# A change to a kernel

A Trainium2 kernel in Tile for eight cores. Each change is traced through the code before it is run; then its result is given, and at the end why.

## The inputs

From the reference program:

~~~python
D_MODEL = 2048
BATCH = 1
SEQ = 256
DEPTH = 1
GRID_W = 64
CTX_LEN = 256
GLA_HEADS = 4
GLA_DK = 128
GLA_DV = 256
GLA_KEY_WIDTH = GLA_HEADS * GLA_DK
GLA_VAL_WIDTH = GLA_HEADS * GLA_DV
GATE_RANK = 16
GATE_TAU = 16.0
CHUNK = 64
FOURIER_GROUPS = 4
FOURIER_GROUP_DIM = 256
FOURIER_WIDTH = FOURIER_GROUPS * FOURIER_GROUP_DIM
N_BRANCHES = 2
D_FF = 4 * D_MODEL
N_MOD = 6
EPS = 1e-6
POS_TEMP = 10000.0
IN_SPLIT_WIDTHS = (GLA_KEY_WIDTH, GLA_KEY_WIDTH, GLA_VAL_WIDTH, GLA_VAL_WIDTH,
                   GATE_RANK, GATE_RANK, FOURIER_WIDTH, N_BRANCHES * D_MODEL)
IN_WIDTH = (2 * GLA_KEY_WIDTH + 2 * GLA_VAL_WIDTH + 2 * GATE_RANK
            + FOURIER_WIDTH + N_BRANCHES * D_MODEL)
kernel_name = "hybrid_fnet_gla_dit_block"
_drawn_inputs = setup_float32
def setup_float32(seed: int = 0) -> dict:
    key = jax.random.key(0)
    ks = jax.random.split(key, 24)
    nrm = lambda k, shape, s: jax.random.normal(k, shape, jnp.float32) * s
    L = DEPTH
    return {
        "x": nrm(ks[0], (BATCH, SEQ, D_MODEL), 1.0),
        "c": nrm(ks[1], (BATCH, D_MODEL), 1.0),
        "ctx": nrm(ks[2], (BATCH, CTX_LEN, D_MODEL), 1.0),
        "c_ctx": nrm(ks[3], (D_MODEL,), 1.0),
        "w_mod": nrm(ks[4], (L, D_MODEL, N_MOD * D_MODEL), 0.5 * D_MODEL ** -0.5),
        "b_mod": nrm(ks[5], (L, N_MOD * D_MODEL), 0.02),
        "norm1_g": 1.0 + nrm(ks[6], (L, D_MODEL), 0.05),
        "norm2_g": 1.0 + nrm(ks[7], (L, D_MODEL), 0.05),
        "w_in": nrm(ks[8], (L, D_MODEL, IN_WIDTH), D_MODEL ** -0.5),
        "w_lr_f": nrm(ks[9], (L, GATE_RANK, GLA_KEY_WIDTH), GATE_RANK ** -0.5),
        "b_lr_f": nrm(ks[10], (L, GLA_KEY_WIDTH), 0.1),
        "w_lr_b": nrm(ks[11], (L, GATE_RANK, GLA_KEY_WIDTH), GATE_RANK ** -0.5),
        "b_lr_b": nrm(ks[12], (L, GLA_KEY_WIDTH), 0.1),
        "gla_norm_g": 1.0 + nrm(ks[13], (L, GLA_DV), 0.05),
        "w_fourier_out": nrm(ks[14], (L, FOURIER_WIDTH, D_MODEL), FOURIER_WIDTH ** -0.5),
        "w_gla_out": nrm(ks[15], (L, GLA_VAL_WIDTH, D_MODEL), GLA_VAL_WIDTH ** -0.5),
        "w_out": nrm(ks[16], (L, D_MODEL, D_MODEL), D_MODEL ** -0.5),
        "w_mlp_in": nrm(ks[17], (L, D_MODEL, D_FF), D_MODEL ** -0.5),
        "w_mlp_out": nrm(ks[18], (L, D_FF, D_MODEL), D_FF ** -0.5),
        "final_norm_g": 1.0 + nrm(ks[19], (D_MODEL,), 0.05),
    }
def setup_float32(seed=0):
    import zlib
    import numpy as np
    out = dict(_drawn_inputs(seed))
    spreads = {}
    factors = {'ctx': 4.508,
     'c_ctx': 6.736,
     'norm1_g': 4.215,
     'norm2_g': 2.803,
     'b_lr_f': 8.0,
     'b_lr_b': 8.0,
     'gla_norm_g': 8.0}
    for name, (base, spread) in spreads.items():
        noise = np.random.default_rng([zlib.crc32(name.encode()), seed]).standard_normal(out[name].shape)
        drawn = base * np.exp(spread * noise) if base else spread * noise
        out[name] = __import__('jax').numpy.asarray(drawn.astype(out[name].dtype))
    for name, factor in factors.items():
        out[name] = (out[name] * factor).astype(out[name].dtype)
    return out
def setup_inputs():
    return {k: jnp.asarray(v).astype(jnp.bfloat16) for k, v in setup_float32(0).items()}
~~~

## The kernel

This version passes the check below. Parts that the changes do not touch are left out, as marked.

~~~python
import numpy as np
import ml_dtypes
from concourse import mybir
import concourse.bass as bass
G8 = [list(range(8))]
A8 = ("core_a", "core_b", "hbm")
BF = mybir.dt.bfloat16
F32 = mybir.dt.float32
ALU = mybir.AluOpType
ACTF = mybir.ActivationFunctionType
EPS = 1e-6
DEPTH = 4
def input_shard_spec():
    return {
        "ctx": (None, A8, None),
        "norm1_g": (None, A8),
        "norm2_g": (None, A8),
        "w_lr_f": (None, None, ("core_a", "core_b")),
        "w_lr_b": (None, None, ("core_a", "core_b")),
        "b_lr_f": (None, ("core_a", "core_b")),
        "b_lr_b": (None, ("core_a", "core_b")),
        "gla_norm_g": (None, "hbm"),
# ... lines 23 to 27 left out
    }
def _bf(a):
    return np.ascontiguousarray(np.asarray(a, np.float32).astype(ml_dtypes.bfloat16))
def _pos():
    n, d, gw = 256, 2048, 64
    row = np.repeat(np.arange(n // gw, dtype=np.float32), gw)
    col = np.tile(np.arange(gw, dtype=np.float32), n // gw)
    qd = d // 4
    om = (1.0 / (10000.0 ** (np.arange(qd, dtype=np.float32) / qd))).astype(np.float32)
    er, ec = row[:, None] * om[None], col[:, None] * om[None]
    return np.concatenate([np.sin(er), np.cos(er), np.sin(ec), np.cos(ec)], -1).astype(np.float32)
def _tables():
    pos = _pos()
    posa = pos
    post = np.zeros((8, 128, 2, 256), np.float32)
    for r in range(8):
        for j in range(2):
            c0 = r * 256 + j * 128
            post[r, :, j, :] = pos[:, c0:c0 + 128].T
    t = np.arange(256)
    th = 2 * np.pi * np.outer(t, t) / 256
    C, S = np.cos(th) / 16, np.sin(th) / 16
    cs = np.concatenate([C, S], 1).reshape(2, 128, 512).transpose(1, 0, 2)
    cd = np.zeros((8, 128, 2, 2, 128), np.float32)
    for r in range(8):
        j = r % 2
        for dt in range(2):
            cd[r, :, dt, 0, :] = C[dt * 128:(dt + 1) * 128, j * 128:(j + 1) * 128]
            cd[r, :, dt, 1, :] = -S[dt * 128:(dt + 1) * 128, j * 128:(j + 1) * 128]
    p = np.arange(128)
    ident = np.eye(128)
    s_, t_ = p[:, None], p[None, :]
    mf = (s_ <= t_).astype(np.float32)
    mb = (s_ >= t_).astype(np.float32)
    selp = np.zeros((128, 136), np.float32)
    selx = np.zeros((128, 128), np.float32)
    for q in range(128):
        rr, pp = q // 16, q % 16
        selp[q, 8 + 8 * pp] = 1
        selx[q, 8 * pp + rr] = 1
    rows = np.zeros((16, 17, 128), np.float32)
    rows[:8, 16, :] = (np.arange(8)[:, None] == (p % 8)[None, :])
    for r in range(16):
        rows[r, r, :] = 1
    consts = np.concatenate([ident, selp, selx, mf, mb], 1)
    pair = (p[:, None] // 2 == p[None, :] // 2) / 2048.0
    grp8 = (p[:, None] // 8 == p[None, :] // 8) / 2048.0
    consts32 = np.concatenate([pair, grp8, ident], 1).astype(np.float32)
    phead = np.zeros((8, 128, 2, 8), np.float32)
    for r in range(8):
        h = r // 2
        phead[r, :, :, 2 * h:2 * h + 2] = 1.0 / 256
    return _bf(posa.reshape(8, 64, 1024)), _bf(post), _bf(cs), _bf(cd), _bf(consts), _bf(rows), consts32, phead.reshape(8, 128, 16)
def kernel(tc, ins, outs):
    nc = tc.nc
    V, A, P, T, SP = nc.vector, nc.scalar, nc.gpsimd, nc.tensor, nc.sync
    out = outs[0]
    posa_t, post_t, cs_t, cd_t, const_t, rows_t, const32_t, phead_t = _tables()
    posa_d = nc.inline_tensor(posa_t, name="tb_posa")
    post_d = nc.inline_tensor(post_t, name="tb_post")
    cs_d = nc.inline_tensor(cs_t, name="tb_cs")
    cd_d = nc.inline_tensor(cd_t, name="tb_cd")
    const_d = nc.inline_tensor(const_t, name="tb_const")
    rows_d = nc.inline_tensor(rows_t, name="tb_rows")
    const32_d = nc.inline_tensor(const32_t, name="tb_constf")
    phead_d = nc.inline_tensor(phead_t, name="tb_phead")
    pid = SP.partition_id()
    r = SP.snap(pid)
    hd = SP.snap(pid // 2)
    ra = A.partition_id()
    mm = T.matmul
    def kp(ap):
        return ap.rearrange("(k p) n -> p k n", p=128)
    def after(d, i):
        tc.add_manual_dep(d.ins, i.ins.name,
                          mybir.DependencyInfo(mybir.DependencyClass.Sync, mybir.DependencyReason.DATA),
                          reason="hold load behind exchange")
    chain = []
    def paced(d, gate=None):
        if gate is not None:
            after(d, gate)
        if len(chain) >= DEPTH:
            after(d, chain[-DEPTH])
        chain.append(d)
    win = ins["w_in"][0]
    wmod = ins["w_mod"][0]
    from contextlib import ExitStack
    with ExitStack() as es:
# ... lines 116 to 120 left out
        def big(shape=None, dt=F32):
            return psb.tile(shape or [128, 512], dt, name="big", tag="big")
        def sml(shape=None, dt=F32):
            return pss.tile(shape or [128, 512], dt, name="sml", tag="sml")
        def tl(shape, dt, name):
            return pool.tile(shape, dt, name=name)
# ... lines 127 to 130 left out
        def rsql(src, n):
            cnt[0] += 1
            y_ = tl([128, n], F32, f"rs{cnt[0]}")
            A.activation(y_[:], src, ACTF.Ln, bias=epst[:])
            A.activation(y_[:], y_[:], ACTF.Exp, scale=-0.5)
            return y_
        nhalf = tl([128, 2], F32, "nhalf")
        V.memset(nhalf[:], -0.5)
        def rsqt(src, n, scale=1.0):
            cnt[0] += 1
            y_ = tl([128, n], F32, f"rs{cnt[0]}")
            V.tensor_scalar(y_[:], src, scale, EPS, op0=ALU.mult, op1=ALU.add)
            P.tensor_tensor(y_[:], y_[:], nhalf[:, 0:n], op=ALU.pow)
            return y_
        def rsqa(src, n):
            cnt[0] += 1
            y_ = tl([128, n], F32, f"rs{cnt[0]}")
            g_ = A.activation(y_[:], src, ACTF.Sqrt, bias=epst[:])
            V.reciprocal(y_[:], y_[:])
            return y_, g_
        inp = tc.sbuf_pool(name="inp", bufs=1)
        pin = inp.__enter__()
        stgc = tc.sbuf_pool(name="stg", bufs=1)
        stg = stgc.__enter__()
        xs = stg.tile([128, 1024], BF, name="xs")
        V1 = tl([32, 128], BF, "V1")
        cst = tl([128, 648], BF, "cst")
        rws = tl([16, 17, 128], BF, "rws")
        cst32 = tl([128, 384], F32, "cst32")
        posa = stg.tile([64, 1024], BF, name="posa")
        A.dma_start(out=xs[64:128, :], in_=ins["ctx"][0].rearrange("i (h f) -> (i h) f", h=2))
        SP.dma_start(out=xs[0:64, :], in_=ins["x"][0, bass.ds(r * 32, 32), :].rearrange("i (h f) -> (i h) f", h=2))
        A.dma_start(out=posa[:], in_=posa_d[bass.ds(ra, 1)].rearrange("o p f -> p (o f)"))
        P.dma_start(out=V1[0:16, :], in_=ins["c"][0].rearrange("(k p) -> k p", p=128))
        P.dma_start(out=cst[:, 0:128], in_=const_d[:, 0:128])
        P.dma_start(out=cst32[:, 0:128], in_=const32_d[:, 0:128])
        P.dma_start(out=V1[16:32, :], in_=ins["c_ctx"].rearrange("(k p) -> k p", p=128))
        ident = cst[:, 0:128]
        selp = cst[:, 128:264]
        selx = cst[:, 264:392]
        mskf = cst[:, 392:520]
        mskb = cst[:, 520:648]
        oneh, e8 = rws, rws[0:8, 16, :]
        pair, grp8, idf = cst32[:, 0:128], cst32[:, 128:256], cst32[:, 256:384]
        wmv = wmod.rearrange("(k p) (s n) -> p k s n", p=128, s=6)
        def load_mod(s, nb=2, gate=None):
            t = wmp.tile([128, 16, 256], BF, name=f"wm{s}", tag="wm")
            for kc in range(nb):
                w_ = 16 // nb
                d = SP.dma_start(out=t[:, kc * w_:(kc + 1) * w_, :],
                                 in_=wmv[:, kc * w_:(kc + 1) * w_, s, bass.ds(r * 256, 256)])
                if gate is not None:
                    paced(d, gate)
            return t
        wm1 = load_mod(1, 4)
        wm0 = load_mod(0, 4)
        V2 = tl([32, 128], BF, "V2")
        bview = ins["b_mod"].rearrange("o (s n) -> (o s) n", s=6)
        for j in range(2):
            SP.dma_start(out=V2[j:12:2, :], in_=bview[:, bass.ds(r * 256 + j * 128, 128)])
        P.dma_start(out=V2[12:14, :], in_=ins["norm1_g"][0].rearrange("(j p) -> j p", p=128))
        P.dma_start(out=V2[14:16, :], in_=ins["norm2_g"][0].rearrange("(j p) -> j p", p=128))
        P.dma_start(out=V2[16:17, :], in_=ins["gla_norm_g"][0:1, :])
        P.dma_start(out=V2[17:18, :], in_=ins["b_lr_f"][0:1, :])
        P.dma_start(out=V2[18:19, :], in_=ins["b_lr_b"][0:1, :])
        wlr = pin.tile([128, 16, 32], BF, name="wlr")
        wvu = pin.tile([128, 16, 384], BF, name="wvu")
        wqkg = pin.tile([128, 16, 3, 128], BF, name="wqkg")
        def ld(dst, src, nb, gate=None):
            w_ = 16 // nb
            for kc in range(nb):
                paced(SP.dma_start(out=dst[:, kc * w_:(kc + 1) * w_], in_=src[:, kc * w_:(kc + 1) * w_]), gate)
        xng = stg.tile([128, 2, 8, 512], BF, name="xng")
        hT = pin.tile([128, 16, 512], BF, name="hT")
        junk = stg.tile([128, 1024], BF, name="junk")
        ssq = tl([128, 2], F32, "ssq")
        for q in range(2):
            f_ = slice(q * 512, q * 512 + 512)
            V.tensor_tensor(xs[0:64, f_], xs[0:64, f_], posa[:, f_], op=ALU.add)
            A.activation(junk[:, f_], xs[:, f_], ACTF.Square, accum_out=ssq[:, q:q + 1])
        pm = sml([128, 1])
        for q in range(2):
            mm(pm[:], pair, ssq[:, q:q + 1], start=(q == 0), stop=(q == 1))
        rstd = rsql(pm[:], 1)
        pv = sml([128, 64], BF)
        T.transpose(pv[:, 0:32], V1[:], ident[0:32, 0:32])
        cT = tl([128, 32], F32, "cT")
        V.tensor_copy(cT[:], pv[:, 0:32])
        ce = tl([128, 32], F32, "ce")
        A.activation(ce[:], cT[:], ACTF.Exp, scale=-1.0)
        V.tensor_scalar(ce[:], ce[:], 1.0, None, op0=ALU.add)
        V.reciprocal(ce[:], ce[:])
        sc = tl([128, 16, 2], BF, "sc")
        V.tensor_tensor(sc[:].rearrange("p k w -> p w k"), cT[:].rearrange("p (w k) -> p w k", w=2),
                        ce[:].rearrange("p (w k) -> p w k", w=2), op=ALU.mult)
        xn = stg.tile([128, 1024], BF, name="xn")
        xo = [tl([128, 4, 2, 64], BF, f"xo{g}") for g in range(2)]
        for g in range(2):
            V.tensor_scalar(xn[:, g * 512:(g + 1) * 512], xs[:, g * 512:(g + 1) * 512], rstd[:], None, op0=ALU.mult)
            pt = big([128, 4, 128], BF)
            for kk in range(4):
                T.transpose(pt[:, kk, :], xn[:, g * 512 + kk * 128:g * 512 + (kk + 1) * 128], ident)
            for h in range(2):
                (A.copy if h else V.tensor_copy)(
                    xo[g][:, :, h, :].rearrange("p k (w i) -> p k w i", w=2),
                    pt[:].rearrange("p k (w i h) -> p h k w i", w=2, h=2)[:, h])
        pmA = sml([128, 4, 2])
        for s, w_ in ((1, wm1), (0, wm0)):
            for k in range(16):
                for j in range(2):
                    mm(pmA[:, 2 * s + j, :], w_[:, k, j * 128:(j + 1) * 128], sc[:, k, :],
                       start=(k == 0 and s == 1 and j == 0), stop=(k == 15), skip_group_check=True)
        pv2 = sml([128, 32], BF)
        T.transpose(pv2[:, 0:19], V2[0:19, :], ident[0:19, 0:19])
        vT = tl([128, 19], F32, "vT")
        V.tensor_copy(vT[:], pv2[:, 0:19])
# ... lines 247 to 250 left out
        b1p = tl([128, 12], F32, "b1p")
        V.tensor_scalar(b1p[:], vT[:, 0:12], 1.0, None, op0=ALU.add)
        mo = tl([128, 2, 2, 2], F32, "mo")
        for j in range(2):
            V.tensor_scalar(mo[:, 1, j, :], pmA[:, 2 + j, :], b1p[:, 2 + j:3 + j], vT[:, 12 + j:13 + j],
                            op0=ALU.add, op1=ALU.mult)
        for j in range(2):
            g_mo = V.tensor_scalar(mo[:, 0, j, :], pmA[:, j, :], bmT(0, j), None, op0=ALU.add)
        mog = tl([128, 8, 8], F32, "mog")
        with tc.collective(replica_groups=G8, shared_outs=[xng[:], mog[:]], sems=3) as cc:
# ... lines 261 to 268 left out
        G = g_mo
        paced(SP.dma_start(out=wlr[:], in_=kp(win[:, 3072:3104])), G)
        wkv = kp(win[:, bass.ds(512 + hd * 128, 128)])
        for kc in (0, 8, 4, 12):
            paced(SP.dma_start(out=wqkg[:, kc:kc + 4, 1, :], in_=wkv[:, kc:kc + 4, :]), G)
        wl2 = tl([32, 2, 128], BF, "wl2")
        V.memset(wl2[:], 0.0)
        after(SP.dma_start(out=wl2[0:16, 0, :], in_=ins["w_lr_f"][0]), G)
        after(SP.dma_start(out=wl2[16:32, 1, :], in_=ins["w_lr_b"][0]), G)
        ld(wqkg[:, :, 0, :], kp(win[:, bass.ds(hd * 128, 128)]), 4, G)
        ld(wvu[:, :, 0:128], kp(win[:, bass.ds(1024 + r * 128, 128)]), 4, G)
        ld(wqkg[:, :, 2, :], kp(win[:, bass.ds(2048 + r * 128, 128)]), 4, G)
        ld(wvu[:, :, 128:384], kp(win[:, bass.ds(3104 + hd * 256, 256)]), 4, G)
        paced(SP.dma_start(out=cst[:, 128:648], in_=const_d[:, 128:648]), G)
        paced(SP.dma_start(out=cst32[:, 128:384], in_=const32_d[:, 128:384]), G)
        wgt = pin.tile([128, 16, 2, 256], BF, name="wgt")
        ld(wgt[:, :, 0, :], kp(win[:, bass.ds(4128 + r * 256, 256)]), 4, G)
        ph = tl([128, 2, 8], F32, "ph")
        paced(SP.dma_start(out=ph[:], in_=phead_d[bass.ds(r, 1)].rearrange("o p (c m) -> p (o c) m", c=2)), G)
        cs = pin.tile([128, 2, 512], BF, name="cs")
        paced(SP.dma_start(out=cs[:], in_=cs_d[:, :, :]), G)
        cd = tl([128, 2, 2, 128], BF, "cd")
        paced(SP.dma_start(out=cd[:], in_=cd_d[bass.ds(r, 1)].rearrange("o p a b m -> p (o a) b m")), G)
        ld(wgt[:, :, 1, :], kp(win[:, bass.ds(4128 + 2048 + r * 256, 256)]), 4, G)
        wfo = tl([128, 8, 256], BF, "wfo")
        wfv = kp(ins["w_fourier_out"][0])
        wgo = tl([128, 8, 256], BF, "wgo")
        wgv = kp(ins["w_gla_out"][0])
        for t_, v_ in ((wfo, wfv), (wgo, wgv)):
            for kc in (0, 4):
                paced(SP.dma_start(out=t_[:, kc:kc + 4, :], in_=v_[:, kc:kc + 4, :]), G)
        wout = tl([128, 16, 256], BF, "wout")
        ld(wout[:], kp(ins["w_out"][0]), 4, G)
        mg_ = mog[:].rearrange("p R (s j w) -> p R s j w", s=2, j=2)
        xgv = xng[:].rearrange("p g R (k h w i) -> p g R k h w i", k=4, h=2, w=2)
        hv = hT[:].rearrange("p k (w R i) -> p k w R i", w=2, R=8)
        korder = [8 * h + 4 * g + kk for g in range(2) for kk in range(4) for h in range(2)]
        for ki, k in enumerate(korder):
            for w in range(2):
                src = xgv[:, (k % 8) // 4, :, k % 4, k // 8, w, :]
                a_ = mg_[:, k // 2, 1, k % 2, w:w + 1]
                s_ = mg_[:, k // 2, 0, k % 2, w:w + 1]
                if (2 * ki + w) % 3 == 1:
                    A.activation(hv[:, k, w], src, ACTF.Identity, bias=s_, scale=a_)
                else:
                    V.tensor_scalar(hv[:, k, w], src, a_, s_, op0=ALU.mult, op1=ALU.add)
        stgc.__exit__(None, None, None)
        glac = tc.sbuf_pool(name="gla", bufs=1, reuse_waits="tile")
        gla = glac.__enter__()
        xc = gla.tile([128, 2, 256], BF, name="xc")
        paced(SP.dma_start(out=xc[:], in_=ins["x"][0, :, bass.ds(r * 256, 256)].rearrange("(a p) n -> p a n", p=128)))
        post = gla.tile([128, 2, 256], BF, name="post")
        paced(SP.dma_start(out=post[:], in_=post_d[bass.ds(r, 1)].rearrange("o p j t -> p (o j) t")))
        after(SP.dma_start(out=rws[:], in_=rows_d[:, :, :]), G)
        warm = tl([128, 512], BF, "warm")
        V.memset(warm[:], 0.0)
        def warmup(n, gate=None):
            for _ in range(n):
                m = mm(sml()[:], warm[:, 0:128], warm[:], start=True, stop=True)
                if gate is not None:
                    after(m, gate)
                    gate = None
        warmup(12, G)
        plr = big([128, 4, 32])
        pk = big()
        for ki, k in enumerate(korder):
            for tt in range(4):
                mm(plr[:, tt, :], hT[:, k, tt * 128:(tt + 1) * 128], wlr[:, k, :], start=(ki == 0 and tt == 0),
                   stop=(ki == 15), skip_group_check=True)
            mm(pk[:], wqkg[:, k, 1, :], hT[:, k, :], start=(ki == 0), stop=(ki == 15))
        lrs = gla.tile([128, 4, 32], BF, name="lrs")
        V.tensor_copy(lrs[:], plr[:])
        kT = gla.tile([128, 512], BF, name="kT")
# ... lines 342 to 344 left out
        lrT = gla.tile([32, 512], BF, name="lrT")
        la = gla.tile([128, 2, 512], F32, name="la")
        sa = gla.tile([128, 2, 512], F32, name="sa")
        vv = gla.tile([128, 4, 128], BF, name="vv")
        qT = gla.tile([128, 256], BF, name="qT")
        pvc = big([128, 4, 128])
        def v_mm(tt):
            for k in range(16):
                mm(pvc[:, tt, :], hT[:, k, tt * 128:(tt + 1) * 128], wvu[:, k, 0:128], start=(k == 0), stop=(k == 15))
        for k in range(16):
            mm(pq[:], wqkg[:, k, 0, :], hT[:, k, 0:256], start=(k == 0), stop=(k == 15))
            if k == 4:
                for tt in range(4):
                    T.transpose(plT[:, tt * 128:(tt + 1) * 128], lrs[:, tt, :], ident)
                V.tensor_copy(lrT[:], plT[:])
            if k == 12:
                pz = [None, None]
                for d, bl in ((0, blf), (1, blb)):
                    pz[d] = big()
                    mm(pz[d][:], wl2[:, d, :], lrT[:], start=True, stop=True)
                    A.activation(sa[:, d, :], pz[d][:], ACTF.Abs, bias=bl)
                    V.tensor_scalar(la[:, d, :], pz[d][:], bl, 0.0, op0=ALU.add, op1=ALU.min)
                for d in range(2):
                    A.activation(sa[:, d, :], sa[:, d, :], ACTF.Exp, scale=-1.0)
                for d in range(2):
                    g_ln = A.activation(sa[:, d, :], sa[:, d, :], ACTF.Ln, bias=1.0)
                    V.tensor_tensor(la[:, d, :], la[:, d, :], sa[:, d, :], op=ALU.subtract)
        V.tensor_scalar(qT[:], pq[:], float(128 ** -0.5), None, op0=ALU.mult)
        for tt in (2, 3, 0, 1):
            v_mm(tt)
        V.tensor_copy(vv[:], pvc[:])
        with tc.issue_after(g_ln.ins):
            A.preload_act_table_set("exp_and_others")
        zer = gla.tile([128, 256], BF, name="zer")
        V.memset(zer[:], 0.0)
        E = [gla.tile([128, 2, 129], F32, name=f"E{d}") for d in range(2)]
        Ec = [gla.tile([128, 257], F32, name=f"Ec{d}") for d in range(2)]
        Pp = gla.tile([128, 2, 5], F32, name="Pp")
        Np = gla.tile([128, 2, 4], F32, name="Np")
        for d in range(2):
            V.memset(E[d][:, :, 0:1], 0.0)
            V.memset(Ec[d][:, 0:1], 0.0)
            V.tensor_tensor_scan(Ec[d][:, 1:257], la[:, d, 256:512], zer[:], 0.0, ALU.add, ALU.add)
            for c in range(2):
                V.tensor_tensor_scan(E[d][:, c, 1:129], la[:, d, c * 128:(c + 1) * 128], zer[:, 0:128], 0.0, ALU.add, ALU.add)
            ends = E[d][:, :, 64:129:64]
            V.tensor_scalar(Pp[:, d, 0:4].rearrange("p (c m) -> p c m", c=2), ends, 1 / 16, None, op0=ALU.mult)
# ... lines 392 to 399 left out
        xqd = [gla.tile([128, 2, 128], BF, name=f"xqd{d}") for d in range(2)]
        xqm = [gla.tile([128, 2, 128], BF, name=f"xqm{d}") for d in range(2)]
        xkm = [gla.tile([128, 2, 128], BF, name=f"xkm{d}") for d in range(2)]
        xke = [gla.tile([128, 128], BF, name=f"xke{d}") for d in range(2)]
        xkc = [gla.tile([128, 256], BF, name=f"xkc{d}") for d in range(2)]
# ... lines 405 to 432 left out
        ge = gla.tile([128, 256], F32, name="ge")
        gs = gla.tile([128, 256], F32, name="gs")
        U = gla.tile([128, 2, 256], BF, name="U")
        pu = big([128, 2, 256])
        def u_mm(tt, ks):
            for k in ks:
                mm(pu[:, tt, :], hT[:, k, tt * 128:(tt + 1) * 128], wvu[:, k, 128:384], start=(k == 0), stop=(k == 15))
        sg = tl([128, 4, 256], F32, "sg")
        pgt = [None, None]
        def gate_seq():
            for g in range(2):
                pgt[g] = big([128, 2, 256])
                for j in range(2):
                    for k in range(16):
                        mm(pgt[g][:, j, :], wgt[:, k, g, j * 128:(j + 1) * 128], hT[:, k, 0:256],
                           start=(k == 0), stop=(k == 15))
                        yield
        gseq = gate_seq()
        def fill(n):
            for _ in range(n):
                next(gseq, None)
        def gates_act(g):
            A.activation(sg[:, 2 * g:2 * g + 2, :], pgt[g][:], ACTF.Tanh, scale=0.5)
        u_mm(0, range(16))
        kec = gla.tile([128, 4, 128], BF, name="kec")
        kee = gla.tile([128, 2, 128], BF, name="kee")
# ... lines 459 to 468 left out
        Sf = gla.tile([128, 2, 128], F32, name="Sf")
        V.tensor_copy(Sf[:], pS[:, 0:2, :])
        Sb = gla.tile([128, 2, 2, 128], BF, name="Sb")
        A.copy(Sb[:, :, 0, :], pS[:, 0:2, :])
        scm = [gla.tile([128, 2, 128], BF, name=f"scm{d}") for d in range(2)]
# ... lines 474 to 481 left out
        for d in range(2):
            T.transpose(pTe[:, d, :], xke[d][:], ident)
        V.tensor_copy(kee[:], pTe[:])
        u_mm(1, range(12, 16))
        V.tensor_copy(U[:], pu[:])
        for d in range(2):
            mm(pS[:, 2 + d, :], kee[:, d, :], vv[:, d, :], start=True, stop=True)
        for d in range(2):
            V.scalar_tensor_tensor(Sb[:, d, 1, :], Sf[:, d, :], etot[:, d:d + 1], pS[:, 2 + d, :],
                                   op0=ALU.mult, op1=ALU.add)
        A.activation(ge[:], pg[:], ACTF.Tanh, scale=0.5)
        V.scalar_tensor_tensor(gs[:], ge[:], 1.0, pg[:], op0=ALU.add, op1=ALU.mult)
        fill(6)
        po = sml([128, 256])
        for c in range(2):
            oc = po[:, c * 128:(c + 1) * 128]
            mm(oc, vv[:, c, :], scm[0][:, c, :], start=True, stop=False)
            mm(oc, vv[:, c, :], scm[1][:, c, :], start=False, stop=False)
            mm(oc, Sb[:, 0, c, :], xqd[0][:, c, :], start=False, stop=False)
            mm(oc, Sb[:, 1, 1 - c, :], xqd[1][:, c, :], start=False, stop=True)
        ones = tl([128, 128], BF, "ones")
        V.memset(ones[:], 1.0)
        onef = tl([128, 128], F32, "onef")
        V.memset(onef[:], 1.0)
        osq = gla.tile([128, 256], BF, name="osq")
        g_osq = A.activation(osq[:], po[:], ACTF.Square)
        with tc.issue_after(g_osq.ins):
            A.preload_act_table_set("sqrt_and_others")
        fill(4)
        pq1 = sml([128, 2])
        for c in range(2):
            mm(pq1[:, c:c + 1], osq[:, c * 128:(c + 1) * 128], ones[:, 0:1], start=True, stop=True)
        oss = gla.tile([128, 2], F32, name="oss")
        g_oss = V.tensor_copy(oss[:], pq1[:])
        og = gla.tile([128, 256], F32, name="og")
# ... lines 517 to 524 left out
        AB = gla.tile([128, 2, 512], BF, name="AB")
        pa = [sml() for _ in range(2)]
        for dt in range(2):
            for tt in range(2):
                mm(pa[dt][:], U[:, tt, dt * 128:(dt + 1) * 128], cs[:, tt, :], start=(tt == 0), stop=(tt == 1))
        V.tensor_copy(AB[:, 0, :], pa[0][:])
        A.copy(AB[:, 1, :], pa[1][:])
        fill(10)
        py = sml([128, 256])
        n = 0
        for dt in range(2):
            for s in range(2):
                mm(py[:], cd[:, dt, s, :], AB[:, dt, s * 256:(s + 1) * 256], start=(n == 0), stop=(n == 3))
                n += 1
        YT = gla.tile([128, 256], BF, name="YT")
        A.copy(YT[:], py[:])
        with tc.collective(replica_groups=G8, shared_outs=[ssg[:], Yg[:], zg[:]], sems=3) as cc:
            inc = cc.remote_dma_broadcast_einops(ssg[:], oss[:], remote_sem=cc.sems[1], repeat="R p f -> S p R f")
            cc.wait_inc(cc.sems[1], inc, acquire=[ssg[:]])
            inc = cc.remote_dma_broadcast_einops(Yg[:], YT[:], remote_sem=cc.sems[0], repeat="R p f -> S p R f")
            cc.wait_inc(cc.sems[0], inc, acquire=[Yg[:]])
            fill(6)
            V.tensor_tensor(ssp[:], ssg[:].rearrange("p R c -> p c R"), ph[:], op=ALU.mult)
            V.reduce_sum(sss[:], ssp[:], axis=mybir.AxisListType.X)
            rz, g_sq = rsqa(sss[:], 2)
            prs = sml([128, 256])
            for c in range(2):
                V.tensor_scalar(dg[:, c * 128:(c + 1) * 128], idf, rz[:, c:c + 1], None, op0=ALU.mult)
            g_prs = mm(prs[:], onef[:], dg[:], start=True, stop=True)
            g_zt = V.scalar_tensor_tensor(zt[:], og[:], gnh[:], prs[:], op0=ALU.mult, op1=ALU.mult)
            inc = cc.remote_dma_broadcast_einops(zg[:], zt[:], remote_sem=cc.sems[2], repeat="R p f -> S p R f")
            cc.wait_inc(cc.sems[2], inc, acquire=[zg[:]])
        fill(64)
        with tc.issue_after(g_zt.ins), tc.issue_after(g_sq.ins):
            gates_act(0)
# ... lines 560 to 564 left out
            t1 = tl([128, 2, 256], F32, "t1")
            V.scalar_tensor_tensor(t1[:], sg[:, 0:2, :], 1.0, pyf[:], op0=ALU.add, op1=ALU.mult)
        xT = tl([128, 2, 256], F32, "xT")
        wm2 = load_mod(2, 4, g_oss)
        wm4 = load_mod(4, 4, g_zt)
# ... lines 570 to 575 left out
        n2r = [tl([128, 1], F32, f"n2r{h}") for h in range(2)]
        grg = tl([16, 128], BF, "grg")
        x1r = [tl([128, 256], BF, f"x1r{h}") for h in range(2)]
        x1 = tl([128, 2, 256], F32, "x1")
# ... lines 580 to 583 left out
        def modvec(w_, idx):
            for j in range(2):
                for k in range(16):
                    mm(pmB[:, 2 * idx + j:2 * idx + j + 1], w_[:, k, j * 128:(j + 1) * 128], sc[:, k, 0:1],
                       start=(k == 0), stop=(k == 15), skip_group_check=True)
        gt1 = tl([128, 2], F32, "gt1")
        a2 = tl([128, 2], F32, "a2")
        gr = tl([2, 128], BF, "gr")
        g2c = tl([128, 2], BF, "g2c")
        with tc.collective(replica_groups=G8, shared_outs=[t_[:] for t_ in mg + z2g + n2g + x1r + [grg]], sems=7) as cc:
            S_ = cc.sems
            bc = cc.remote_dma_broadcast_einops
            for h in range(2):
                hs = slice(h * 128, h * 128 + 128)
                pyg = big([128, 2, 128])
                for j in range(2):
                    for k in range(8):
                        last_pyg = mm(pyg[:, j, :], wgo[:, k, j * 128:(j + 1) * 128], zg[:, k, hs], start=(k == 0), stop=(k == 7))
                V.scalar_tensor_tensor(t2[:, :, hs], sg[:, 2:4, hs], 1.0, pyg[:], op0=ALU.add, op1=ALU.mult)
                g_mt = V.tensor_tensor(mt[h][:], t2[:, :, hs], t1[:, :, hs], op=ALU.add)
                inc = bc(mg[h][:], mt[h][:].rearrange("p j t -> p (j t)"), remote_sem=S_[h], repeat="R p f -> S p R f")
                cc.wait_inc(S_[h], inc, acquire=[mg[h][:]])
            wm3 = load_mod(3, 4, g_zt)
            modvec(wm2, 0)
            V.tensor_tensor(gt1[:], pmB[:, 0:2], vT[:, 4:6], op=ALU.add)
            V.tensor_scalar(gt1[:], gt1[:], 0.5, None, op0=ALU.mult)
            warmup(1)
            pxc = sml([128, 2, 256], BF)
            for j in range(2):
                for a in range(2):
                    T.transpose(pxc[:, j, a * 128:(a + 1) * 128], xc[:, a, j * 128:(j + 1) * 128], ident)
            V.tensor_tensor(xT[:], pxc[:], post[:], op=ALU.add)
            modvec(wm4, 2)
            V.tensor_tensor(a2[:], pmB[:, 4:6], b1p[:, 8:10], op=ALU.add)
            V.tensor_tensor(a2[:], a2[:], vT[:, 14:16], op=ALU.mult)
            warmup(3)
            glac.__exit__(None, None, None)
            inp.__exit__(None, None, None)
            late = es.enter_context(tc.sbuf_pool(name="late", bufs=1, reuse_waits="tile"))
            def tl2(shape, dt, name):
                return late.tile(shape, dt, name=name)
            w1 = tl2([128, 16, 1024], BF, "w1")
            w2 = tl2([128, 8, 2048], BF, "w2")
            incx = 0
            def norm_row(h):
                pn2 = sml([128, 1])
                for n in range(2):
                    mm(pn2[:], x1q[:, n, h * 128:h * 128 + 128], ones[:, 0:1], start=(n == 0), stop=(n == 1))
                A.copy(n2r[h][:], pn2[:])
                inc = bc(n2g[h][:], n2r[h][:], remote_sem=S_[4 + h], repeat="R p f -> S p R f")
                cc.wait_inc(S_[4 + h], inc, acquire=[n2g[h][:]])
            g_z2 = [None, None]
            for h in range(2):
                hs = slice(h * 128, h * 128 + 128)
                mgv = mg[h][:].rearrange("p R (j t) -> p (R j) t", j=2)
                for n in range(2):
                    pY = big([128, 128])
                    for k in range(16):
                        mm(pY[:], wout[:, k, n * 128:(n + 1) * 128], mgv[:, k, :], start=(k == 0), stop=(k == 15))
                    V.scalar_tensor_tensor(x1[:, n, hs], pY[:], gt1[:, n:n + 1], xT[:, n, hs], op0=ALU.mult, op1=ALU.add)
                    g_z2[h] = V.tensor_scalar(z2[h][:, n, 0:128], x1[:, n, hs], a2[:, n:n + 1], None, op0=ALU.mult)
                    if h == 0 and n == 1:
                        modvec(wm3, 1)
                        V.tensor_tensor(z2[0][:, :, 128], pmB[:, 2:4], vT[:, 6:8], op=ALU.add)
                    if h == 1 and n == 0:
                        norm_row(0)
# ... lines 650 to 655 left out
            for i in range(16):
                paced(SP.dma_start(out=w1[:, i:i + 1, :], in_=w1v[:, i:i + 1, :]), g_mt if i < 5 else g_z2[0])
            wm5 = load_mod(5, 4, g_z2[0])
            g8 = tl2([8, 256], BF, "g8")
            after(SP.dma_start(out=g8[:], in_=ins["final_norm_g"].rearrange("(c f) -> c f", c=8)), g_z2[0])
            w2v = kp(ins["w_mlp_out"][0])
            for c in range(4):
                for i in range(4):
                    paced(SP.dma_start(out=w2[:, 2 * i:2 * i + 2, c * 512:(c + 1) * 512],
                                       in_=w2v[:, 2 * i:2 * i + 2, c * 512:(c + 1) * 512]), g_z2[0])
            hid = tl2([128, 8, 256], BF, "hid")
# ... lines 667 to 669 left out
            def rbcast(h):
                ns = tl2([128, 1], F32, f"ns{h}")
                V.reduce_sum(ns[:], n2g[h][:].rearrange("p R o -> p (R o)"), axis=mybir.AxisListType.X)
                y = rsqt(ns[:], 1, 1.0 / 2048)
                dn = tl2([128, 128], F32, f"dn{h}")
                V.tensor_scalar(dn[:], idf, y[:], None, op0=ALU.mult)
                pr = sml([128, 128])
                mm(pr[:], onef[:], dn[:], start=True, stop=True)
                rb2[h] = tl2([128, 1, 128], F32, f"rb2{h}")
                A.copy(rb2[h][:, 0], pr[:])
# ... lines 680 to 684 left out
            LAG = 6
# ... lines 686 to 688 left out
            for kk in range(16 + LAG):
# ... lines 690 to 720 left out
                if kk == 20:
# ... lines 722 to 724 left out
                    incx += bc(grg[:], gr[:], remote_sem=S_[6], repeat="R p f -> S (R p) f")
            cc.wait_inc(S_[6], incx, acquire=[grg[:], x1r[0][:], x1r[1][:]])
        for gi, (a, b) in enumerate(groups):
            m_ = b - a
# ... lines 729 to 734 left out
        for q in range(2):
            V.tensor_tensor(u1b[:, 4 * q:4 * q + 4, :], pB[q][:], rb2[1][:].to_broadcast([128, 4, 128]), op=ALU.mult)
            for n in range(4 * q, 4 * q + 4):
                A.activation(u1b[:, n, :], u1b[:, n, :], ACTF.Relu, bias=bi[:, n:n + 1])
# ... lines 739 to 746 left out
        def finish(h):
            fj = tl2([128, 256], BF, f"fj{h}")
            fs = tl2([128, 1], F32, f"fs{h}")
            A.activation(fj[:], pX[h][:], ACTF.Square, accum_out=fs[:])
            pf = big([128, 1])
            mm(pf[:], grp8, fs[:], start=True, stop=True)
            fr, _ = rsqa(pf[:], 1)
            V.scalar_tensor_tensor(fos[h][:], pX[h][:], fr[:], gf[:], op0=ALU.mult, op1=ALU.mult)
        with tc.collective(replica_groups=G8, shared_outs=[t_[:] for t_ in rcv[:7] + rcv[7] + fgl], sems=13) as cc:
# ... lines 756 to 758 left out
            def unit_mm(c, h, e=0, parts=1, mid=None):
                w_ = 512 // parts
                pp = pps[c, h, e] = big([128, w_])
                for k in range(8):
                    mm(pp[:], hid[:, k, h * 128:h * 128 + 128], w2[:, k, c * 512 + e * w_:c * 512 + (e + 1) * w_],
                       start=(k == 0), stop=(k == 7))
                    if k == 3 and mid is not None:
                        mid()
            def unit_send(c, h, e=0, parts=1):
                w_ = 512 // parts
                snd = sndp.tile([128, w_], BF, name="snd", tag="snd")
                g_snd[0] = V.tensor_tensor(snd[:], pps[c, h, e][:], gt2b[:, c * 512 + e * w_:c * 512 + (e + 1) * w_], op=ALU.mult)
                t_ = rcv[4 * h + c][e] if parts == 2 else rcv[4 * h + c]
                sm = cc.sems[10] if e else cc.sems[4 * h + c]
                inc = bc(t_[:], snd[:], remote_sem=sm, rearrange="R (S p) f -> S (R p) f")
                cc.wait_inc(sm, inc, acquire=[t_[:]])
            def reduce_half(h):
                for c in range(4):
                    for e in range(2):
                        off = 8 - (2 * c + e)
                        src = rcv[7][e][:] if (c, h) == (3, 1) else rcv[4 * h + c][:, e * 256:(e + 1) * 256]
                        last = mm(pX[h][:], selp[:, off:off + 128], src, start=False,
                                  stop=(c == 3 and e == 1), skip_group_check=True)
                return last
            def send_half(h):
                finish(h)
                n_ = len(fg[h])
                w_ = 128 // n_
                for u in range(n_):
                    sm = cc.sems[(8, 9)[h] if u == 0 else 11]
                    inc = bc(fg[h][u][:], fos[h][u * w_:(u + 1) * w_, :], remote_sem=sm, repeat="R p f -> S p R f")
                    cc.wait_inc(sm, inc, acquire=[fg[h][u][:]])
            unit_mm(0, 0)
            unit_mm(1, 0)
            for q in range(4):
                pb = sml()
                for v in range(4):
                    mm(pb[:, v * 128:(v + 1) * 128], oneh[:, 4 * q + v, :], grg[:], start=True, stop=True)
                A.copy(gt2b[:, q * 512:(q + 1) * 512], pb[:])
            A.activation(nhalf[:, 0:1], epst[:], ACTF.Sqrt)
            unit_send(0, 0)
            unit_send(1, 0)
            pX = [pss.tile([128, 256], F32, name=f"pX{h}", tag="sml") for h in range(2)]
            unit_mm(0, 1)
            for e in range(2):
                mm(pX[e][:], selx, x1r[e][:], start=True, stop=False, skip_group_check=True)
            unit_send(0, 1)
            for c, h in [(2, 0), (3, 0), (1, 1)]:
                unit_mm(c, h)
                unit_send(c, h)
            last = reduce_half(0)
            with tc.issue_after(last.ins):
# ... lines 811 to 817 left out
                send_half(1)
        after(SP.dma_start(out=outv[0], in_=fg[0][0][:]), g_snd[0])
        SP.dma_start(out=outv[1][0:64], in_=fg[1][0][:])
        A.dma_start(out=outv[1][64:128], in_=fg[1][1][:])
~~~

## The check

Each version is built for the chip and then run in the instruction-level simulator with its race detector on. The run must end, and the outputs must be finite and agree with the reference within bounds. A version can fail by a data race, a semaphore race, a deadlock, NaN or inf, wrong values, a read of memory that it has not written, or a refusal by the build. The simulator fills memory that was never written with NaN and refuses most reads of bytes that still belong to an earlier tile. Tile gives a tile its slot at its first write; tiles of one tag take their slots in the order in which the code first writes them, while other ready work may be reordered; a deadlock over slots is found when the kernel is built. The race detector takes semaphore waits and drains, with what follows from them, as order. Queue order serves between TensorE's matmuls and transposes, except in the row-tile case below; on another engine it does not order a compute instruction's write after an earlier compute instruction's read, whatever the distance. It also counts as data races, when nothing orders them, two engines on one PSUM bank and 32-partition quadrant, reads included; two matmuls from different row tiles of one tiling mode into one bank and quadrant; and two Pool instructions in which different Q7 cores both read or both write the same 16 partitions, the cores being counted from each operand's start partition. A wait on an engine's compute instruction covers its earlier compute instructions. Most reads of SBUF or PSUM bytes last written under another tensor's name are refused, padding included.

## Change 1, to the kernel above

~~~diff
--- before.py
+++ after.py
@@ -39,11 +39,14 @@
 def _tables():
     pos = _pos()
     posa = pos
-    post = np.zeros((8, 128, 2, 256), np.float32)
+    post = np.zeros((8, 128, 2, 68), np.float32)
     for r in range(8):
         for j in range(2):
             c0 = r * 256 + j * 128
-            post[r, :, j, :] = pos[:, c0:c0 + 128].T
+            if r < 4:
+                post[r, :, j, 0:4] = pos[::64, c0:c0 + 128].T
+            else:
+                post[r, :, j, 4:68] = pos[0:64, c0:c0 + 128].T
     t = np.arange(256)
     th = 2 * np.pi * np.outer(t, t) / 256
     C, S = np.cos(th) / 16, np.sin(th) / 16
@@ -65,31 +68,24 @@
         rr, pp = q // 16, q % 16
         selp[q, 8 + 8 * pp] = 1
         selx[q, 8 * pp + rr] = 1
-    rows = np.zeros((16, 17, 128), np.float32)
-    rows[:8, 16, :] = (np.arange(8)[:, None] == (p % 8)[None, :])
-    for r in range(16):
-        rows[r, r, :] = 1
-    consts = np.concatenate([ident, selp, selx, mf, mb], 1)
     pair = (p[:, None] // 2 == p[None, :] // 2) / 2048.0
     grp8 = (p[:, None] // 8 == p[None, :] // 8) / 2048.0
-    consts32 = np.concatenate([pair, grp8, ident], 1).astype(np.float32)
+    consts = np.concatenate([ident, pair, grp8, selp, selx, mf, mb], 1)
     phead = np.zeros((8, 128, 2, 8), np.float32)
     for r in range(8):
         h = r // 2
         phead[r, :, :, 2 * h:2 * h + 2] = 1.0 / 256
-    return _bf(posa.reshape(8, 64, 1024)), _bf(post), _bf(cs), _bf(cd), _bf(consts), _bf(rows), consts32, phead.reshape(8, 128, 16)
+    return _bf(posa.reshape(8, 64, 1024)), _bf(post), _bf(cs), _bf(cd), _bf(consts), phead.reshape(8, 128, 16)
 def kernel(tc, ins, outs):
     nc = tc.nc
     V, A, P, T, SP = nc.vector, nc.scalar, nc.gpsimd, nc.tensor, nc.sync
     out = outs[0]
-    posa_t, post_t, cs_t, cd_t, const_t, rows_t, const32_t, phead_t = _tables()
+    posa_t, post_t, cs_t, cd_t, const_t, phead_t = _tables()
     posa_d = nc.inline_tensor(posa_t, name="tb_posa")
     post_d = nc.inline_tensor(post_t, name="tb_post")
     cs_d = nc.inline_tensor(cs_t, name="tb_cs")
     cd_d = nc.inline_tensor(cd_t, name="tb_cd")
     const_d = nc.inline_tensor(const_t, name="tb_const")
-    rows_d = nc.inline_tensor(rows_t, name="tb_rows")
-    const32_d = nc.inline_tensor(const32_t, name="tb_constf")
     phead_d = nc.inline_tensor(phead_t, name="tb_phead")
     pid = SP.partition_id()
     r = SP.snap(pid)
@@ -154,23 +150,22 @@
         stg = stgc.__enter__()
         xs = stg.tile([128, 1024], BF, name="xs")
         V1 = tl([32, 128], BF, "V1")
-        cst = tl([128, 648], BF, "cst")
-        rws = tl([16, 17, 128], BF, "rws")
+        cst = tl([128, 904], BF, "cst")
         cst32 = tl([128, 384], F32, "cst32")
         posa = stg.tile([64, 1024], BF, name="posa")
         A.dma_start(out=xs[64:128, :], in_=ins["ctx"][0].rearrange("i (h f) -> (i h) f", h=2))
         SP.dma_start(out=xs[0:64, :], in_=ins["x"][0, bass.ds(r * 32, 32), :].rearrange("i (h f) -> (i h) f", h=2))
         A.dma_start(out=posa[:], in_=posa_d[bass.ds(ra, 1)].rearrange("o p f -> p (o f)"))
         P.dma_start(out=V1[0:16, :], in_=ins["c"][0].rearrange("(k p) -> k p", p=128))
-        P.dma_start(out=cst[:, 0:128], in_=const_d[:, 0:128])
-        P.dma_start(out=cst32[:, 0:128], in_=const32_d[:, 0:128])
+        P.dma_start(out=cst[:, 0:256], in_=const_d[:, 0:256])
         P.dma_start(out=V1[16:32, :], in_=ins["c_ctx"].rearrange("(k p) -> k p", p=128))
         ident = cst[:, 0:128]
-        selp = cst[:, 128:264]
-        selx = cst[:, 264:392]
-        mskf = cst[:, 392:520]
-        mskb = cst[:, 520:648]
-        oneh, e8 = rws, rws[0:8, 16, :]
+        selp = cst[:, 384:520]
+        selx = cst[:, 520:648]
+        mskf = cst[:, 648:776]
+        mskb = cst[:, 776:904]
+        V.tensor_copy(cst32[:, 0:128], cst[:, 128:256])
+        e8 = ident[0:8, 0:8].rearrange("k (o f) -> k o f", o=1).to_broadcast([8, 16, 8])
         pair, grp8, idf = cst32[:, 0:128], cst32[:, 128:256], cst32[:, 256:384]
         wmv = wmod.rearrange("(k p) (s n) -> p k s n", p=128, s=6)
         def load_mod(s, nb=2, gate=None):
@@ -279,16 +274,15 @@
         ld(wvu[:, :, 0:128], kp(win[:, bass.ds(1024 + r * 128, 128)]), 4, G)
         ld(wqkg[:, :, 2, :], kp(win[:, bass.ds(2048 + r * 128, 128)]), 4, G)
         ld(wvu[:, :, 128:384], kp(win[:, bass.ds(3104 + hd * 256, 256)]), 4, G)
-        paced(SP.dma_start(out=cst[:, 128:648], in_=const_d[:, 128:648]), G)
-        paced(SP.dma_start(out=cst32[:, 128:384], in_=const32_d[:, 128:384]), G)
+        after(SP.dma_start(out=cst[:, 256:904], in_=const_d[:, 256:904]), G)
         wgt = pin.tile([128, 16, 2, 256], BF, name="wgt")
         ld(wgt[:, :, 0, :], kp(win[:, bass.ds(4128 + r * 256, 256)]), 4, G)
         ph = tl([128, 2, 8], F32, "ph")
-        paced(SP.dma_start(out=ph[:], in_=phead_d[bass.ds(r, 1)].rearrange("o p (c m) -> p (o c) m", c=2)), G)
+        after(SP.dma_start(out=ph[:], in_=phead_d[bass.ds(r, 1)].rearrange("o p (c m) -> p (o c) m", c=2)), G)
         cs = pin.tile([128, 2, 512], BF, name="cs")
         paced(SP.dma_start(out=cs[:], in_=cs_d[:, :, :]), G)
         cd = tl([128, 2, 2, 128], BF, "cd")
-        paced(SP.dma_start(out=cd[:], in_=cd_d[bass.ds(r, 1)].rearrange("o p a b m -> p (o a) b m")), G)
+        after(SP.dma_start(out=cd[:], in_=cd_d[bass.ds(r, 1)].rearrange("o p a b m -> p (o a) b m")), G)
         ld(wgt[:, :, 1, :], kp(win[:, bass.ds(4128 + 2048 + r * 256, 256)]), 4, G)
         wfo = tl([128, 8, 256], BF, "wfo")
         wfv = kp(ins["w_fourier_out"][0])
@@ -317,9 +311,8 @@
         gla = glac.__enter__()
         xc = gla.tile([128, 2, 256], BF, name="xc")
         paced(SP.dma_start(out=xc[:], in_=ins["x"][0, :, bass.ds(r * 256, 256)].rearrange("(a p) n -> p a n", p=128)))
-        post = gla.tile([128, 2, 256], BF, name="post")
-        paced(SP.dma_start(out=post[:], in_=post_d[bass.ds(r, 1)].rearrange("o p j t -> p (o j) t")))
-        after(SP.dma_start(out=rws[:], in_=rows_d[:, :, :]), G)
+        post = gla.tile([128, 2, 68], BF, name="post")
+        after(SP.dma_start(out=post[:], in_=post_d[bass.ds(r, 1)].rearrange("o p j t -> p (o j) t")), G)
         warm = tl([128, 512], BF, "warm")
         V.memset(warm[:], 0.0)
         def warmup(n, gate=None):
@@ -375,6 +368,8 @@
         V.tensor_copy(vv[:], pvc[:])
         with tc.issue_after(g_ln.ins):
             A.preload_act_table_set("exp_and_others")
+        P.tensor_copy(cst32[:, 128:256], cst[:, 256:384])
+        P.tensor_copy(cst32[:, 256:384], ident)
         zer = gla.tile([128, 256], BF, name="zer")
         V.memset(zer[:], 0.0)
         E = [gla.tile([128, 2, 129], F32, name=f"E{d}") for d in range(2)]
@@ -543,7 +538,7 @@
             cc.wait_inc(cc.sems[1], inc, acquire=[ssg[:]])
             inc = cc.remote_dma_broadcast_einops(Yg[:], YT[:], remote_sem=cc.sems[0], repeat="R p f -> S p R f")
             cc.wait_inc(cc.sems[0], inc, acquire=[Yg[:]])
-            fill(6)
+            fill(12)
             V.tensor_tensor(ssp[:], ssg[:].rearrange("p R c -> p c R"), ph[:], op=ALU.mult)
             V.reduce_sum(sss[:], ssp[:], axis=mybir.AxisListType.X)
             rz, g_sq = rsqa(sss[:], 2)
@@ -612,7 +607,12 @@
             for j in range(2):
                 for a in range(2):
                     T.transpose(pxc[:, j, a * 128:(a + 1) * 128], xc[:, a, j * 128:(j + 1) * 128], ident)
-            V.tensor_tensor(xT[:], pxc[:], post[:], op=ALU.add)
+            for j in range(2):
+                xv = xT[:, j, :].rearrange("p (a b) -> p a b", b=64)
+                V.tensor_tensor(xv, pxc[:, j, :].rearrange("p (a b) -> p a b", b=64),
+                                post[:, j, 4:68].rearrange("p (o b) -> p o b", o=1).to_broadcast([128, 4, 64]), op=ALU.add)
+                V.tensor_tensor(xv, xv, post[:, j, 0:4].rearrange("p (a o) -> p a o", o=1).to_broadcast([128, 4, 64]),
+                                op=ALU.add)
             modvec(wm4, 2)
             V.tensor_tensor(a2[:], pmB[:, 4:6], b1p[:, 8:10], op=ALU.add)
             V.tensor_tensor(a2[:], a2[:], vT[:, 14:16], op=ALU.mult)
@@ -793,7 +793,7 @@
             for q in range(4):
                 pb = sml()
                 for v in range(4):
-                    mm(pb[:, v * 128:(v + 1) * 128], oneh[:, 4 * q + v, :], grg[:], start=True, stop=True)
+                    mm(pb[:, v * 128:(v + 1) * 128], ident[0:16, 4 * q + v:4 * q + v + 1].to_broadcast([16, 128]), grg[:], start=True, stop=True)
                 A.copy(gt2b[:, q * 512:(q + 1) * 512], pb[:])
             A.activation(nhalf[:, 0:1], epst[:], ACTF.Sqrt)
             unit_send(0, 0)
~~~

### Trace

1. Hunks in order:
   - `post` table becomes [8,128,2,68].
   - `rows` and `consts32` tables go; `consts` becomes 128+128+128+136+128+128+128 = 904 columns.
   - `rws` goes; `cst` is [128,904], its slices move, a VectorE copy fills `cst32[:, 0:128]`, and `e8` is a broadcast of `ident`.
   - The second `cst` load covers 256:904; it, `ph` and `cd` go from `paced` to `after(…, G)`.
   - `post` is [128,2,68], gated on G; the `rws` load goes.
   - Two Pool copies fill `cst32[:, 128:384]`.
   - `fill(6)` becomes `fill(12)`.
   - The `xT` add becomes four VectorE adds.
   - The `gt2b` matmuls take a broadcast `ident` column.

2. Column map of `consts`: ident 0:128, pair 128:256, grp8 256:384, selp 384:520, selx 520:648, mf 648:776, mb 776:904. The slices `selp = cst[:, 384:520]`, `selx = cst[:, 520:648]`, `mskf = cst[:, 648:776]`, `mskb = cst[:, 776:904]` match exactly. The loads 0:256 and 256:904 cover all 904 columns without overlap.

3. Does bf16 storage damage `pair` or `grp8`? Their entries are 0 or 1/2048 = 2^-11, exact in bf16, and identity is exact too. The widened fp32 copies equal the old table.

4. Who writes `cst32` before each read?
   - 0:128 is written by `V.tensor_copy(cst32[:, 0:128], cst[:, 128:256])` after the Pool-queue load in program order. Its first reader is `mm(pm[:], pair, …)`, traced later, so Tile places a wait on each link.
   - 128:256 and 256:384 are written by the `P.tensor_copy` lines after `vv`.
   - The printed readers, `dg` with `idf`, `dn` and `mm(pf[:], grp8, …)`, all come later. No printed line between the old load and the new copies reads them. Lines 342 to 344 are left out, and the printed code around them points to psum names such as `pq` and `plT`.

5. Are the Pool copies legal and free of the core rule? Both operands are in SBUF, so the PSUM ban does not apply. Source and destination start at partition 0, so core k reads and writes its own partitions 16k to 16k+15 in both. The two copies write disjoint columns and neither reads the other's output. Can they stall Pool for ever? The first waits for the `cst[:, 256:904]` load, which waits on `g_mo`, a VectorE instruction of the earlier phase. Nothing in that path waits on the later Pool work, so no cycle forms.

6. Do the bytes of `post` mean the same? `pos` columns 0 to 1023 depend on t//64 and 1024 to 2047 on t%64.
   - Rank 0, j=0: c0=0, `pos[::64, 0:128].T` is [128,4], and columns 4:68 stay zero.
   - Rank 3, j=1: c0=896, ending at 1024, still in the row half.
   - Rank 4: c0=1024, `pos[0:64, …].T` is [128,64], and 0:4 stays zero.
   - Rank 7, j=1 ends at 2048.
   
   For t = 64a+b the sum is `post[4+b] + post[a]`, one of them zero, so it equals the old entry.

7. Shapes of the four adds: `xT[:, j, :]` viewed with b=64 is [128,4,64]; `pxc[:, j, :]` gives the same. `post[:, j, 4:68]` becomes [128,1,64] broadcast to [128,4,64], and `post[:, j, 0:4]` becomes [128,4,1] broadcast to the same. The first add has one PSUM input, within the limit of one that the Trainium skill gives for VectorE. The second reads only SBUF and both inputs start at partition 0, so no quadrant mismatch arises. It updates `xv` in place at equal addresses; the read after write between VectorE neighbours is visible to Tile, which emits the wait. `tensor_tensor` has no 2-port mode, so in-place order is not split. All four transposes into `pxc` come before the adds in program order, and Tile serializes that bank.

8. Does `post` land on live bytes, having left the pacing chain? It sits in `gla` with `reuse_waits="tile"`, opened after `stgc.__exit__`. The pool wait, not the chain, covers old staging tiles, and `xc` directly before already needs it on the same SP queue. The gate G is an additional wait. The last readers of `post` precede `glac.__exit__`.

9. The other dropped pacing: apart from the gate, `paced` only adds waits on an older DMA. `ph`, `cd` and the constants go to tiles written once by those loads, and readers wait on the loads themselves. The later entries of `chain` refer to earlier DMAs only, so no backward edge appears.

10. `fill(12)`: `gate_seq` yields 64 times, 32 per g. Printed fills before it are 6+4+10 = 20, so 12 reach 32; left-out lines may add more. Could an earlier `pgt[1]` wait on a slot freed only later? Between this fill and `fill(64)` the printed tile is `prs = sml()`, with no other `big` and no reader of an older `big`. So the order of first writes on `big` stays, and nothing in the gap could have freed a slot. `gates_act(0)` still comes after all 64 matmuls. This closes.

11. `gt2b` operands: `ident[0:16, r:r+1]` with r = 4q+v from 0 to 15, broadcast to [16,128]. Row k is 1 only for k=r, identical to `rows[r, r, :] = 1`. Both operands start at partition 0 with K=16. A zero column step lies in the range that the Trainium skill gives for fast weight load, -1,023 to 1,024. PSUM offsets v*128 to 512 columns fit one bank as before.

12. `e8` is [8,16,8], element (k,o,f) = 1 where k=f. Flattened, column p = 8o+f gives k = p%8, the old row 16 of `rws`. Its use is in left-out lines. Each stationary row has 128 elements, steps 0 and 1 along the partition, which an access pattern can encode; partition is dim 0. Whether the unseen call accepts two free dimensions cannot be read here, so a small build risk stays.

13. Space: `rws` frees 17*128*2 = 4352 bytes per partition, `cst` adds 256*2 = 512, and `post` falls from 1024 to 272. The total falls. Printed uses of `oneh` and `rws` are all replaced.

14. Weighing: no printed line gives a fault. The riskiest new access is the late fill of `cst32[:, 128:384]` from Pool; it closes because `dg`, `dn` and `pf` come after it in program order and Tile waits on it. The remaining doubt is the 3-D `e8` at its unseen matmul. The forecast is a pass.

Verdict before the run: it passes the check (chance of passing: 84 in 100).

### Result

The version was refused by the build.

~~~text
AssertionError: matmul: the stationary operand (lhsT) lowers to [[904, 8], [0, 16], [1, 8]], which must be a [K, M] pattern with exactly one free dimension (got 3 dims including the partition dim); slice or rearrange lhsT so its free dims merge (the compiler back end: "RHS AP can only have one free dimension")
~~~

## Trying a fix

The message refuses a stationary operand `[[904, 8], [0, 16], [1, 8]]`: row pitch 904 with 8 partitions, then 16 repeats at step 0 and 8 elements at step 1. That is the new `e8`, the 8 by 8 corner of `ident` in the 904-column `cst`, broadcast to [8,16,8]. Steps 0 and 1 cannot merge, and `lhsT` takes one free dimension; step 12 left this open. The old `rws[0:8, 16, :]` was one run of 128. A repair can supply that run. A VectorE copy at the definition writes the repeats into an [8,128] tile, so the left-out matmul, which likely names `e8`, needs no edit. The `gt2b` operand lowers to `[[904, 16], [0, 128]]`, one free dimension, and stays.

~~~diff
--- before.py
+++ after.py
@@ -166,5 +166,8 @@
         mskb = cst[:, 776:904]
         V.tensor_copy(cst32[:, 0:128], cst[:, 128:256])
-        e8 = ident[0:8, 0:8].rearrange("k (o f) -> k o f", o=1).to_broadcast([8, 16, 8])
+        e8t = tl([8, 128], BF, "e8t")
+        V.tensor_copy(e8t[:].rearrange("k (o f) -> k o f", o=16),
+                      ident[0:8, 0:8].rearrange("k (o f) -> k o f", o=1).to_broadcast([8, 16, 8]))
+        e8 = e8t[:]
         pair, grp8, idf = cst32[:, 0:128], cst32[:, 128:256], cst32[:, 256:384]
         wmv = wmod.rearrange("(k p) (s n) -> p k s n", p=128, s=6)
~~~

`e8` becomes a contiguous [8,128] bf16 operand with one at k = p%8, as before the change. The copy waits only for the `cst[:, 0:256]` load, like its VectorE neighbour, and Tile orders the later matmul after it. The tile adds 256 bytes per partition against 4352 freed with `rws`. The refused build may have hidden a second fault, chiefly the zero-step `gt2b` operand, which comes later in the code; its single free dimension makes a pass likely. Chance of passing: 87 in 100.

The patched version passed the check.

The run confirms that `e8` as one contiguous run of 128 passes the build and that the rest of the change passes the check, the zero-step `gt2b` operand included; the patched version was not run on a chip. The patch cures the fault for the check. It gives up only the storage-free view, at the cost of one VectorE copy and a small tile. That the left-out matmul names `e8` was a guess, marked likely; the patch changed only the making of `e8` and the refusal went away, so the run bears it out.

## Why change 1 failed

The rule that decides the case is the message's own, which also quotes the compiler back end: a matmul's stationary operand must be a [K, M] pattern with exactly one free dimension. Before the change `rws[0:8, 16, :]` met it, because the repeats were stored in the table as one run. The patched version stores them again, in `e8t`, with element 8o+f of row k still 1 only where k = f.

On a chip. The build refuses this version, so no program exists and nothing reaches a chip.

The trace in hindsight. Step 12 reached the place and went wrong there. It wrote "steps 0 and 1 along the partition, which an access pattern can encode", taking what an access pattern in general can hold for what a stationary operand may be. It then left "Whether the unseen call accepts two free dimensions cannot be read here", as "a small build risk", and step 14 named another access as the riskiest. Step 14's "no printed line gives a fault" is false too: the printed `e8` line makes the very pattern that the message refuses.

The printed code does not state the rule, but it gave a reason to weigh the risk higher. The stationary operand of every printed `mm` has one free dimension, and the old `e8` had one too, while the new one is [8,16,8] with a zero step. Step 11 checked the `gt2b` operand's values, start partition and zero column step, but did not count its free dimensions; it has one, and the patched version passes with that line unchanged.

The counts of steps 2, 10 and 13 hold: 904 columns, 20 printed fills before `fill(12)`, and 4352 bytes freed by `rws`.

To carry over. When a table row that feeds a matmul as its stationary operand is replaced by a broadcast or rearranged view, write the view out as [step, count] pairs and merge the free dimensions: for a matmul without a DoubleRow `perf_mode`, the builder accepts a stationary operand only with exactly one left.
